# A change to a kernel

A Trainium2 kernel in Tile. Each change is traced through the code before it is run; then its result is given, and at the end why.

## The inputs

From the reference program:

~~~python
D_MODEL = 1024
BATCH = 1
SEQ = 256
DEPTH = 2
GRID_W = 64
CTX_LEN = 256
Q_BLOCK = 128
EPS = 1e-6
ROPE_THETA = 10000.0
A_HEADS = 6
A_KV_HEADS = 2
A_GROUP = A_HEADS // A_KV_HEADS
A_HEAD_DIM = 128
A_Q_WIDTH = A_HEADS * A_HEAD_DIM
A_KV_WIDTH = A_KV_HEADS * A_HEAD_DIM
B_GROUPS = 4
B_GROUP_DIM = 64
B_WIDTH = B_GROUPS * B_GROUP_DIM
EVEN_IN = A_Q_WIDTH + 2 * A_KV_WIDTH + B_WIDTH
EVEN_OUT = A_Q_WIDTH + B_WIDTH
EVEN_SPLIT = (A_Q_WIDTH, A_Q_WIDTH + A_KV_WIDTH, A_Q_WIDTH + 2 * A_KV_WIDTH)
C_HEADS = 8
C_QK_DIM = 64
C_V_DIM = 128
C_QK_WIDTH = C_HEADS * 2 * C_QK_DIM
C_V_WIDTH = C_HEADS * C_V_DIM
ODD_IN = 2 * C_QK_WIDTH + C_V_WIDTH
ODD_OUT = C_V_WIDTH
N_GROUPS = 4
EXPERTS_PER_GROUP = 4
N_EXPERTS = N_GROUPS * EXPERTS_PER_GROUP
TOP_K = 2
D_EXPERT = 512
kernel_name = "hybrid_gqa_fnet_diffattn_hmoe_dit"
_first_inputs = setup_inputs
_narrow_inputs = setup_inputs
~~~

The reference program's inputs, by name, type and shape:

~~~text
x: float32 [1, 256, 1024]
c: float32 [1, 1024]
ctx: float32 [1, 256, 1024]
c_ctx: float32 [1024]
w_ada: float32 [2, 1024, 6144]
b_ada: float32 [2, 6144]
w_in_even: float32 [1, 1024, 1536]
w_out_even: float32 [1, 1024, 1024]
a_q_gain: float32 [1, 128]
a_k_gain: float32 [1, 128]
b_gain: float32 [1, 4, 64]
w_in_odd: float32 [1, 1024, 3072]
w_out_odd: float32 [1, 1024, 1024]
c_lambda_q1: float32 [1, 64]
c_lambda_k1: float32 [1, 64]
c_lambda_q2: float32 [1, 64]
c_lambda_k2: float32 [1, 64]
c_head_gain: float32 [1, 128]
w_group: float32 [2, 1024, 4]
b_group: float32 [2, 4]
w_router: float32 [2, 1024, 16]
b_router: float32 [2, 16]
w_gate: float32 [2, 16, 1024, 512]
w_up: float32 [2, 16, 1024, 512]
w_down: float32 [2, 16, 512, 1024]
final_gain: float32 [1024]
~~~

## The kernel

This version passes the check below. Parts that the changes do not touch are left out, as marked.

~~~python
import math
from contextlib import ExitStack
import numpy as np
import concourse.bass as bass
import concourse.tile as tile
from concourse import mybir
from concourse._compat import with_exitstack
F32 = mybir.dt.float32
F32R = mybir.dt.float32r
BF16 = mybir.dt.bfloat16
I32 = mybir.dt.int32
AF = mybir.ActivationFunctionType
ALU = mybir.AluOpType
AX = mybir.AxisListType
P = 128
D = 1024
KT = 8
EPS = 1e-6
NE = 16
DE = 512
NFIX = 2
LAM_INIT = 0.8 - 0.6 * math.exp(-0.3)
CAPS = (
    (192, 192) + (128,) * 4 + (64,) * 8 + (128,) * NFIX,
    (192, 192) + (128,) * 2 + (64,) * 2 + (32,) * 8 + (128,) * NFIX,
)
PLAN = (
# ... lines 28 to 31 left out
MAXSLOTS = max(sum(c) for c in CAPS)
def bases(layer):
    return [sum(CAPS[layer][:r]) for r in range(NE)]
class Cols:
    def __init__(self):
        self.parts, self.at, self.n = [], {}, 0
    def add(self, name, a):
        a = np.asarray(a, np.float32).reshape(P, -1)
        self.at[name] = (self.n, self.n + a.shape[1])
        self.n += a.shape[1]
        self.parts.append(a)
    def array(self):
        return np.ascontiguousarray(np.concatenate(self.parts, axis=1))
# ... lines 45 to 54 left out
    def lay(a):
        return a.astype(np.float32).reshape(2, P, dim).transpose(1, 0, 2)
    return lay(cos), lay(sin)
def const_cols():
# ... lines 59 to 61 left out
    c.add("iota128", np.tile(np.arange(P), (P, 1)))
    small = []
    tok = np.stack([np.repeat(np.arange(P)[:, None], 4, 1), np.tile(np.arange(4) * P, (P, 1))], axis=2)
    c.add("tokid", tok)
    row = lambda v: np.tile(np.asarray(v, np.float32), (P, 1))
    c.add("iota16", row(np.arange(NE)))
    c.add("adj", row([-1e6 * (e + 1) if e < NFIX else NE - 1 - e for e in range(NE)]))
    for l in range(2):
        c.add(f"base{l}", row(bases(l)))
        c.add(f"cap{l}", row(CAPS[l]))
    c.add("first", row([4, 3, 2, 1]))
    return c
def rope_table(dim):
    return np.ascontiguousarray(np.concatenate(rope_cols(dim), axis=2))
# ... lines 76 to 88 left out
CC = const_cols()
DC = dft_cols()
SMALL = [("a_q_gain", 128), ("a_k_gain", 128), ("b_gain", 256), ("c_head_gain", 128),
         ("bias0", 20), ("bias1", 20), ("c_lambda_q1", 64), ("c_lambda_k1", 64), ("c_lambda_q2", 64),
         ("c_lambda_k2", 64)]
SMALL_AT = {}
_n = 0
# ... lines 96 to 98 left out
NSMALL = _n
@with_exitstack
def hybrid_kernel(ctx: ExitStack, tc: tile.TileContext, A: dict, dbg=None):
    nc = tc.nc
    V, S, T, G = nc.vector, nc.scalar, nc.tensor, nc.gpsimd
    pool = ctx.enter_context(tc.tile_pool(name="keep", bufs=1))
    RING = 3
    ring = ctx.enter_context(tc.tile_pool(name="ring", bufs=1))
    psum = ctx.enter_context(tc.tile_pool(name="psum", bufs=1, space=bass.MemoryType.PSUM))
    dram = ctx.enter_context(tc.tile_pool(name="scratch", bufs=1, space=bass.MemoryType.DRAM))
    more = {"at": 0, "pools": []}
    class Open:
        def __init__(self, name, side):
            self.cm = tc.tile_pool(name=name, bufs=1, side=side, reuse_waits="tile")
            self.pool = self.cm.__enter__()
        def tile(self, *a, **k):
            return self.pool.tile(*a, **k)
        def close(self):
            self.cm.__exit__(None, None, None)
    def left(name):
        return Open(name, "left")
    def right(name):
        return Open(name, "right")
    def piece(shape, name, wide=False):
        if wide:
            i = more["at"] % (RING + sum(n for _, n in more["plan"]))
            more["at"] += 1
            i -= RING
            for j, (key, n) in enumerate(more["plan"]):
                if 0 <= i < n:
                    return more[key].tile(shape, F32, name=name, tag="piece", bufs=n)
                i -= n
        return ring.tile(shape, F32, name=name, tag="piece", bufs=RING)
    def mm(name="mm"):
        return psum.tile([P, 512], F32, name=name, tag="mm", bufs=5)
    def tr(name="tr"):
        return psum.tile([P, 512], F32, name=name, tag="tr", bufs=2)
    def aux(name):
        return psum.tile([P, 512], F32, name=name, tag="aux", bufs=1)
    xt = pool.tile([P, 4, D], F32, name="xt")
    cvec = pool.tile([P, 2, KT], F32, name="cvec")
    S.dma_start(cvec[:, 0, :], A["c"].rearrange("o (p k) -> p (o k)", p=P))
    S.dma_start(cvec[:, 1, :], A["c_ctx"].rearrange("(p k) -> p k", p=P))
    for tb in range(4):
        src = A["x"] if tb < 2 else A["ctx"]
        r = (tb % 2) * P
        S.dma_start(xt[:, tb, :], src[0, r:r + P, :])
    cst = pool.tile([P, CC.n], F32, name="cst")
    G.dma_start(cst, A["consts"])
    bias = pool.tile([P, 40], F32, name="bias")
    G.dma_start(bias, A["small"][:, SMALL_AT["bias0"][0]:SMALL_AT["bias1"][1]].to_broadcast([P, 40]))
    def C(name):
        a, b = CC.at[name]
        return cst[:, a:b]
    def params(wk, names):
        out = {}
        for n in names:
            a, b = SMALL_AT[n]
            out[n] = wk.tile([P, b - a], F32, name=n)
            G.dma_start(out[n], A["small"][:, a:b].to_broadcast([P, b - a]))
        return out
    ident = C("ident")
    eps = pool.tile([P, 1], F32, name="eps")
    V.memset(eps, EPS)
    cs = pool.tile([P, KT, 32], F32, name="cs")
    V.memset(cs, 0.0)
    tri = pool.tile([P, P], BF16, name="tri")
    ones = pool.tile([P, P], BF16, name="ones")
    V.tensor_copy(tri, C("tri"))
    V.memset(ones, 1.0)
    tokid = pool.tile([P, 4, 2], BF16, name="tokid")
    V.tensor_copy(tokid, C("tokid").rearrange("p (t two) -> p t two", two=2))
    fold = pool.tile([P, 32], F32, name="fold")
    V.tensor_tensor(out=fold, in0=ident[:, 0:32], in1=ident[:, 32:64], op=ALU.add)
    V.tensor_tensor(out=fold, in0=fold, in1=ident[:, 64:96], op=ALU.add)
    V.tensor_tensor(out=fold, in0=fold, in1=ident[:, 96:128], op=ALU.add)
    wrt = [pool.tile([P, KT, 32], F32, name=f"wrt{l}") for l in range(2)]
    def load_router(l):
        V.memset(wrt[l], 0.0)
        G.dma_start(wrt[l][:, :, 0:4], A["w_group"][l].rearrange("(k p) g -> p k g", p=P))
        G.dma_start(wrt[l][:, :, 4:20], A["w_router"][l].rearrange("(k p) g -> p k g", p=P))
    lam = pool.tile([P, 8], F32, name="lam")
    hg = pool.tile([P, P], F32, name="hg")
    nlam = lam[:, 5:6]
    def make_lam(wk):
        prm = params(wk, ("c_lambda_q1", "c_lambda_k1", "c_lambda_q2", "c_lambda_k2", "c_head_gain"))
        lt = wk.tile([P, 2, 64], F32, name="lt")
        for i in range(2):
            V.tensor_tensor(out=lt[:, i, :], in0=prm[f"c_lambda_q{i + 1}"], in1=prm[f"c_lambda_k{i + 1}"], op=ALU.mult)
        V.reduce_sum(lam[:, 0:2], lt, axis=AX.X)
        S.activation(lam[:, 2:4], lam[:, 0:2], AF.Exp)
        V.tensor_tensor(out=lam[:, 4:5], in0=lam[:, 2:3], in1=lam[:, 3:4], op=ALU.subtract)
        V.tensor_scalar(lam[:, 5:6], lam[:, 4:5], LAM_INIT, -1.0, op0=ALU.add, op1=ALU.mult)
        V.tensor_scalar(hg, prm["c_head_gain"], 1.0 - LAM_INIT, None, op0=ALU.mult)
    h2d = dram.tile([512, D], F32, name="h2d")
    yd = dram.tile([MAXSLOTS, D], F32, name="yd")
    modd = [dram.tile([6, 2, D], F32, name=f"modd{l}") for l in range(2)]
    modc = [pool.tile([P, 2, KT, 2], F32, name=f"modc{l}") for l in range(2)]
    for v in range(2):
        S.activation(cs[:, :, v], cvec[:, v, :], AF.Silu)
    def split(hi, lo, src):
        S.copy(hi, src)
        V.tensor_tensor(out=lo, in0=src, in1=hi.bitcast(F32), op=ALU.subtract)
    def mm3(ps, a, b, start, stop):
        T.matmul(ps, a[0], b[0], start=start, stop=False)
        T.matmul(ps, a[1], b[0], start=False, stop=False)
        T.matmul(ps, a[0], b[1], start=False, stop=stop)
    ada_ps, ada_w, turn_b, brow = {}, {}, [0], []
    def ada_rooms(wk):
        for i in range(2):
            brow.append(wk.tile([P, 512], F32, name=f"brow{i}"))
            V.memset(brow[i], 0.0)
        brow.append(wk)
    def ada_load(l, pair, q, wide=False):
        w = piece([P, 2, 2048], "wada", wide)
        src = A["w_ada"][l].rearrange("(p k) n -> p k n", p=P)
        nc.sync.dma_start(w, src[:, 2 * q:2 * q + 2, 2048 * pair:2048 * pair + 2048])
        ada_w[l, pair, q] = w
    def ada_mm(l, pair, q):
        if q == 0:
            ada_ps[l, pair] = aux("ada")
        ps = ada_ps[l, pair]
        w = ada_w.pop((l, pair, q))
        for k in range(2):
            kt = 2 * q + k
            for j in range(4):
                T.matmul(ps[32 * j:32 * j + 32], cs[:, kt, :], w[:, k, 512 * j:512 * j + 512],
                         start=(kt == 0), stop=(kt == KT - 1))
        if q == 3:
            b = brow[turn_b[0] % 2]
            turn_b[0] += 1
# ... lines 230 to 232 left out
            m = brow[2].tile([P, 512], F32, name="mod", bufs=1)
# ... lines 234 to 249 left out
    def mod_row(dst, l, seg, v):
        G.dma_start(dst, modd[l][seg, v:v + 1, :].to_broadcast([P, D]))
    def ada_first_load(s):
        w = piece([P, KT, 2, 256], "wada0")
        src = A["w_ada"][0].rearrange("(p k) (g n) -> p k g n", p=P, g=6)
        nc.sync.dma_start(w, src[:, :, 0:2, 256 * s:256 * s + 256])
        ada_w["first", s] = w
    b0 = {}
    def first_bias(wk):
        b = b0[0] = wk.tile([P, 4, P], F32, name="b0")
        b0[1] = wk
        V.memset(b, 0.0)
        rows = A["b_ada"][0:1, 0:2048].rearrange("o (g s h n) -> (o g) h s n", g=2, s=4, h=2)
        for g in range(2):
            for v in range(2):
                G.dma_start(b[64 * g + v:64 * g + 64:32], rows[g])
    def ada_first(s):
# ... lines 267 to 272 left out
        m = b0[1].tile([P, P], F32, name="mod0", bufs=2)
        V.tensor_tensor(out=m, in0=ps[:, 0:128], in1=b0[0][:, s, :], op=ALU.add)
# ... lines 275 to 279 left out
    def rstd_of(dst, ss, n, tmp):
        S.activation(tmp, ss, AF.Sqrt, bias=eps, scale=1.0 / n)
        V.reciprocal(dst, tmp)
    def row_rstd(xn, ss, tb):
        S.activation(xn, xt[:, tb, :], AF.Square, accum_out=ss[:, 0:1])
        rstd_of(ss[:, 2:3], ss[:, 0:1], D, ss[:, 1:2])
# ... lines 286 to 296 left out
        V.tensor_tensor(out=dst.rearrange("p (h d) -> p h d", h=nh), in0=src.rearrange("p (h d) -> p h d", h=nh),
                        in1=cos[:, None, :].to_broadcast([P, nh, dim]), op=ALU.mult)
        V.tensor_tensor(out=dst, in0=dst, in1=t, op=ALU.add)
    def load_cols(name, src, c0, n=512):
        w = piece([P, KT, n], name)
        nc.sync.dma_start(w, src.rearrange("(k p) n -> p k n", p=P)[:, :, c0:c0 + n])
        return w
    def project(wk, hT, groups, tick):
        AHEAD = 2
        flat = [(g, kt) for g in groups for kt in range(KT)]
        parts, ps = {}, {}
        for i in range(len(flat) + AHEAD):
            if i < len(flat):
# ... lines 310 to 312 left out
                wh = wk.tile([P, 512], F32R, name="wh", bufs=AHEAD + 1)
                wl = wk.tile([P, 512], F32R, name="wl", bufs=AHEAD + 1)
                split(wh, wl, w[:, kt, :])
                parts[i] = (wh, wl)
            if i >= AHEAD:
                (w, tbs, before, done), kt = flat[i - AHEAD]
                if kt == 0:
                    ps = {tb: mm() for tb in tbs}
                b = parts.pop(i - AHEAD)
                for tb in tbs:
                    c = slice(128 * tb, 128 * tb + 128)
                    mm3(ps[tb], (hT[0][:, kt, c], hT[1][:, kt, c]), b, kt == 0, kt == KT - 1)
                if kt == KT - 1:
                    done(ps)
                tick()
    def out_project(wk, yT, w, g1, tbs, hook, done):
        for h in range(2):
            sp = []
            for kt in range(KT):
                sp.append([wk.tile([P, 512], F32R, name=f"wo{i}", bufs=KT) for i in range(2)])
            for n, tb in enumerate(tbs):
                ps = mm()
                for kt in range(KT):
                    if n == 0:
                        split(sp[kt][0], sp[kt][1], w[h][:, kt, :])
                    c = slice(128 * tb, 128 * tb + 128)
                    mm3(ps, (yT[0][:, kt, c], yT[1][:, kt, c]), sp[kt], kt == 0, kt == KT - 1)
                t = wk.tile([P, 512], F32, name="rs", bufs=2)
                V.tensor_tensor(out=t, in0=ps, in1=g1[tb // 2][:, 512 * h:512 * h + 512], op=ALU.mult)
                xs = xt[:, tb, 512 * h:512 * h + 512]
                V.tensor_tensor(out=xs, in0=xs, in1=t, op=ALU.add)
                if h == 1:
                    done(tb)
                hook(h, n)
    def layer_even(fill):
        keep = left("even")
        qT = keep.tile([P, 6, 512], F32, name="qT")
        kT = keep.tile([P, 2, 512], F32, name="kT")
        vs = keep.tile([P, 4, 256], F32, name="vs")
        gs = keep.tile([P, 4, 256], F32, name="gs")
        ada_rooms(keep)
        wk = right("proj")
        w_a = piece([P, KT, 512], "win")
        for s in range(4):
            ada_first_load(s)
            src = A["w_in_even"][0].rearrange("(k p) n -> p k n", p=P)
            nc.sync.dma_start(w_a[:, 2 * s:2 * s + 2, :], src[:, 2 * s:2 * s + 2, 512:1024])
        w_b = load_cols("win", A["w_in_even"][0], 0)
        w_c = load_cols("win", A["w_in_even"][0], 1024)
        prm = params(wk, ("a_q_gain", "a_k_gain", "b_gain"))
        first_bias(wk)
        rt = wk.tile([P, 2, 256], F32, name="rt")
        G.dma_start(rt, A["rope_e"])
        hT = [wk.tile([P, KT, 512], F32R, name=f"hT{i}") for i in range(2)]
        xT = wk.tile([P, KT, 512], F32, name="xT")
        for tb in range(4):
            xn = wk.tile([P, D], F32, name="xn", bufs=2)
            ss = wk.tile([P, 4], F32, name="ss", bufs=2)
            row_rstd(xn, ss, tb)
            V.tensor_scalar(xn, xt[:, tb, :], ss[:, 2:3], None, op0=ALU.mult)
            for half in range(2):
                pt = tr()
                for j in range(4):
                    kt = 4 * half + j
                    T.transpose(pt[:, 128 * j:128 * j + 128], xn[:, 128 * kt:128 * kt + 128], ident)
                dst = xT[:, 4 * half:4 * half + 4, 128 * tb:128 * tb + 128]
                (V.tensor_copy if half else S.copy)(dst, pt.rearrange("p (k t) -> p k t", k=4))
        def modulate(kt):
            if kt % 2 == 0:
                ada_first(kt // 2)
            for v in range(2):
                a = xT[:, kt, 256 * v:256 * v + 256]
                V.tensor_scalar(a, a, modc[0][:, 1, kt, v:v + 1], modc[0][:, 0, kt, v:v + 1],
                                op0=ALU.mult, op1=ALU.add)
            split(hT[0][:, kt, :], hT[1][:, kt, :], xT[:, kt, :])
        late = []
        def tick():
            if late:
                late.pop(0)()
        def interleave(first, second):
            for i, f in enumerate(first):
                late.append(f)
                if i:
                    late.append(second[i - 1])
            late.append(second[-1])
        def qk_done(names):
            def done(ps):
                qs = {}
                for tb in ps:
                    qs[tb] = wk.tile([P, 512], F32, name="qn", bufs=4)
                    S.copy(qs[tb], ps[tb])
                def norm(tb):
                    qn = qs[tb]
                    sq = wk.tile([P, 512], F32, name="sq", tag="w2k", bufs=3)
                    s4 = wk.tile([P, 12], F32, name="s4", bufs=2)
# ... lines 408 to 411 left out
                    for j, (kind, _) in enumerate(names):
                        c = slice(128 * j, 128 * j + 128)
                        V.scalar_tensor_tensor(qn[:, c], qn[:, c], s4[:, 8 + j:9 + j],
                                               prm["a_q_gain" if kind == "q" else "a_k_gain"],
                                               op0=ALU.mult, op1=ALU.mult)
                    if tb < 2:
                        qs[tb] = wk.tile([P, 512], F32, name="qr", bufs=2)
                        rope(lambda n: wk.tile([P, 512], F32, name=n, tag="w2k", bufs=3), qs[tb], qn, tb, 4, 128, rt)
                def turn(tb):
                    pt = tr()
                    for j in range(4):
                        c = slice(128 * j, 128 * j + 128)
                        T.transpose(pt[:, c], qs[tb][:, c], ident)
                    n = len([k for k, _ in names if k == "q"])
                    i0 = names[0][1]
                    S.copy(qT[:, i0:i0 + n, 128 * tb:128 * tb + 128],
                           pt[:, :128 * n].rearrange("p (h t) -> p h t", h=n))
                    if n < 4:
                        V.tensor_copy(kT[:, :, 128 * tb:128 * tb + 128],
                                      pt[:, 128 * n:].rearrange("p (h t) -> p h t", h=2))
                interleave([lambda tb=tb: norm(tb) for tb in ps], [lambda tb=tb: turn(tb) for tb in ps])
            return done
        def vf_done(ps):
            fs = {}
            for tb in ps:
                fs[tb] = wk.tile([P, 512], F32, name="qn", bufs=4)
                S.copy(fs[tb], ps[tb])
            def norm(tb):
                V.tensor_copy(vs[:, tb, :], fs[tb][:, 0:256])
                s4 = wk.tile([P, 12], F32, name="s4", bufs=2)
                sq = wk.tile([P, 512], F32, name="sq", tag="w2k", bufs=3)
                S.activation(sq[:, 0:256], fs[tb][:, 256:512], AF.Square)
                V.reduce_sum(s4[:, 0:4], sq[:, 0:256].rearrange("p (h d) -> p h d", h=4), axis=AX.X)
                rstd_of(s4[:, 8:12], s4[:, 0:4], 64, s4[:, 4:8])
                for j in range(4):
                    c = slice(64 * j, 64 * j + 64)
                    V.scalar_tensor_tensor(gs[:, tb, c], fs[tb][:, 256 + 64 * j:320 + 64 * j], s4[:, 8 + j:9 + j],
                                           prm["b_gain"][:, c], op0=ALU.mult, op1=ALU.mult)
            for tb in ps:
                late.append(lambda tb=tb: norm(tb))
        steps = [0]
        def ticks():
            tick()
            steps[0] += 1
            if steps[0] > KT and steps[0] % 2 == 1:
                fill()
        tbs = (0, 1, 2, 3)
        project(wk, hT, [(w_a, tbs, modulate, qk_done([("q", 4), ("q", 5), ("k", 0), ("k", 1)])),
                         (w_b, tbs, None, qk_done([("q", i) for i in range(4)])),
                         (w_c, tbs, None, vf_done)], ticks)
        while late:
            tick()
        wk.close()
        yp = right("yT")
        yT = [yp.tile([P, KT, 512], F32R, name=f"yT{i}") for i in range(2)]
        def put(k, c0, ps, n):
            split(yT[0][:, k, c0:c0 + n], yT[1][:, k, c0:c0 + n], ps)
        wk = left("att")
        make_lam(wk)
        dft = wk.tile([P, DC.n], F32, name="dft")
        G.dma_start(dft, A["dft"])
        units = [(v, kvh, h, qb) for v in range(2) for kvh in (1, 0) for h in range(3) for qb in range(2)]
        es_, pTs = {}, {}
        def keys(v):
            return (0, 4) if v == 0 else (2, 2)
        def scores(i):
            v, kvh, h, qb = units[i]
            kb0, nkb = keys(v)
            nk = 128 * nkb
            q0 = 256 * v + 128 * qb
            ps = mm("sc")
            T.matmul(ps[:, :nk], qT[:, 3 * kvh + h, q0:q0 + 128], kT[:, kvh, 128 * kb0:128 * kb0 + nk],
                     start=True, stop=True)
            a = wk.tile([P, 4], F32, name="a", bufs=5)
            V.reduce_max(a[:, 0:1], ps[:, :nk], axis=AX.X)
            V.tensor_scalar(a[:, 1:2], a[:, 0:1], -(128.0 ** -0.5), None, op0=ALU.mult)
            e = wk.tile([P, 512], F32, name="e", bufs=4)
            S.activation(e[:, :nk], ps[:, :nk], AF.Exp, bias=a[:, 1:2], scale=128.0 ** -0.5,
                         accum_out=a[:, 2:3])
            V.reciprocal(a[:, 3:4], a[:, 2:3])
            V.tensor_scalar(e[:, :nk], e[:, :nk], a[:, 3:4], None, op0=ALU.mult)
            es_[i] = e
        def turned(i):
            v, kvh, h, qb = units[i]
            kb0, nkb = keys(v)
            nk = 128 * nkb
            if qb == 0:
                pTs[i // 2] = wk.tile([P, 4, 256], F32, name="pT", bufs=3)
            e = es_.pop(i)
            pt = tr()
            for kb in range(nkb):
                T.transpose(pt[:, 128 * kb:128 * kb + 128], e[:, 128 * kb:128 * kb + 128], ident)
            dst = pTs[i // 2][:, :nkb, 128 * qb:128 * qb + 128]
            (V.tensor_copy if qb else S.copy)(dst, pt[:, :nk].rearrange("p (k t) -> p k t", k=nkb))
        def values(i):
            v, kvh, h, qb = units[2 * i]
            kb0, nkb = keys(v)
            pT = pTs.pop(i)
            po = mm("av")
            for kb in range(nkb):
                T.matmul(po[:, :256], vs[:, kb0 + kb, 128 * kvh:128 * kvh + 128], pT[:, kb, :],
                         start=(kb == 0), stop=(kb == nkb - 1))
            put(3 * kvh + h, 256 * v, po[:, :256], 256)
        def fourier(v):
            ab = wk.tile([P, 2, 512], F32, name="ab", bufs=1)
# ... lines 517 to 519 left out
            for half in range(2):
                ps = mm("fa")
                for kb in range(2):
                    T.matmul(ps, gs[:, 2 * v + kb, 128 * half:128 * half + 128], cs_[:, kb, :],
                             start=(kb == 0), stop=(kb == 1))
                (V.tensor_copy if half else S.copy)(ab[:, half, :], ps)
            yield
            for half in range(2):
# ... lines 528 to 552 left out
    def layer_odd(fill, combine, close_moe):
        wk = right("proj")
        rt = wk.tile([P, 2, 128], F32, name="rt")
        G.dma_start(rt, A["rope_o"])
        hT = [wk.tile([P, KT, 512], F32R, name=f"hT{i}") for i in range(2)]
        def prepare(tb):
            v = tb // 2
            combine(tb)
            xn = wk.tile([P, D], F32, name="xn", bufs=2)
            ss = wk.tile([P, 4], F32, name="ss", bufs=2)
            row_rstd(xn, ss, tb)
            S.activation(xn, xt[:, tb, :], AF.Copy, scale=ss[:, 2:3])
            hf = wk.tile([P, KT, P], F32, name="hf", bufs=2)
# ... lines 566 to 582 left out
        def open_keep():
            close_moe()
            kp["pool"] = keep = left("odd")
            kp["qT"] = keep.tile([P, 8, 2, 256], F32, name="qT")
            kp["kT"] = keep.tile([P, 8, 512], F32, name="kT")
            kp["vs"] = keep.tile([P, 4, D], F32, name="vs")
            G.memset(kp["qT"], 0.0)
# ... lines 590 to 592 left out
        def tick():
            if late:
                late.pop(0)()
            if "pool" in kp:
                fill()
        def v_done(half):
            def done(ps):
                for tb in ps:
                    (S.copy if tb % 2 else V.tensor_copy)(kp["vs"][:, tb, 512 * half:512 * half + 512], ps[tb])
            return done
        def qk_done(kind, half):
            def done(ps):
                qs = {}
                for tb in ps:
                    qs[tb] = wk.tile([P, 512], F32, name="qn", bufs=4)
                    S.copy(qs[tb], ps[tb])
                def turned(tb):
                    qn = qs[tb]
                    if tb < 2:
                        qs[tb] = wk.tile([P, 512], F32, name="qr", bufs=2)
                        rope(lambda n: wk.tile([P, 512], F32, name=n, bufs=2), qs[tb], qn, tb, 8, 64, rt)
                def turn(tb):
# ... lines 615 to 620 left out
                    if kind == "k":
                        (V.tensor_copy if tb % 2 else S.copy)(kp["kT"][:, 4 * half:4 * half + 4, t0:t0 + 128], pv)
                    else:
                        for m in range(2):
                            r = slice(64 * m, 64 * m + 64)
                            (V.tensor_copy if m else S.copy)(kp["qT"][r, 4 * half:4 * half + 4, m, t0:t0 + 128], pv[r])
                tbs = list(ps)
                for i, tb in enumerate(tbs):
# ... lines 629 to 644 left out
        yT = [yp.tile([P, KT, 256], F32R, name=f"yT{i}") for i in range(2)]
        wk = left("att")
        units = [(qb, h) for qb in range(2) for h in range(8)]
        es_, dTs, os_ = {}, {}, {}
        def scores(i):
            qb, h = units[i]
            a = wk.tile([P, 8], F32, name="a", bufs=4)
# ... lines 652 to 659 left out
            for m in range(2):
                e = wk.tile([P, 512], F32, name="e", bufs=6)
# ... lines 662 to 667 left out
        def turned(i):
            e = es_.pop(i)
            pt = tr()
            for kb in range(4):
                T.transpose(pt[:, 128 * kb:128 * kb + 128], e[:, 128 * kb:128 * kb + 128], ident)
            dTs[i] = wk.tile([P, 4, P], F32, name="dT", bufs=3)
            S.copy(dTs[i], pt.rearrange("p (k t) -> p k t", k=4))
        def values(i):
            qb, h = units[i]
            if h == 0:
                os_[qb] = yp.tile([P, 8, P], F32, name="o", bufs=2)
            dT = dTs.pop(i)
            po = mm("av")
            for kb in range(4):
                T.matmul(po[:, :128], dT[:, kb, :], vs[:, kb, 128 * h:128 * h + 128], start=(kb == 0), stop=(kb == 3))
            S.copy(os_[qb][:, h, :], po[:, :128])
        def head_norm(qb):
            o = os_[qb]
            sq = wk.tile([P, 8, P], F32, name="osq", bufs=1)
            S.activation(sq, o, AF.Square)
            b = wk.tile([P, 24], F32, name="b", bufs=2)
            V.reduce_sum(b[:, 0:8], sq, axis=AX.X)
            rstd_of(b[:, 16:24], b[:, 0:8], 128, b[:, 8:16])
            for h in range(8):
                V.scalar_tensor_tensor(o[:, h, :], o[:, h, :], b[:, 16 + h:17 + h], hg, op0=ALU.mult, op1=ALU.mult)
        def head_turn(qb):
            for half in range(2):
                pt = tr()
                for j in range(4):
                    T.transpose(pt[:, 128 * j:128 * j + 128], os_[qb][:, 4 * half + j, :], ident)
                c = (slice(None), slice(4 * half, 4 * half + 4), slice(128 * qb, 128 * qb + 128))
                split(yT[0][c], yT[1][c], pt.rearrange("p (k t) -> p k t", k=4))
# ... lines 700 to 718 left out
    def unit_plan(l):
        base, units = bases(l), []
        for kind, *rs in PLAN[l]:
            if kind == "w":
                blocks = [[(base[r], 128, j)] for j, r in enumerate(rs)]
                blocks.append([(base[r] + 128, 64, j) for j, r in enumerate(rs)])
            else:
                blocks = [[(base[r], 128 // len(rs), j) for j, r in enumerate(rs)]]
            units.append((rs, blocks))
        return units
    class Experts:
        def __init__(self, l):
            self.l, self.w, self.regs, self.perm = l, {}, {}, None
            self.todo = [(r, which) for rs, _ in unit_plan(l) for which in range(3) for r in rs]
        def issue(self, n=None, queue=None):
            n = len(self.todo) if n is None else n
            for r, which in self.todo[:n]:
                self.load(r, which, queue or nc.sync)
            del self.todo[:n]
        def load(self, r, which, queue):
            if r >= NE - NFIX:
                pick = lambda a: a[self.l, r - (NE - NFIX)]
            else:
                if r not in self.regs:
                    self.regs[r] = nc.sync.value_load(self.perm[0:1, r:r + 1], min_val=0, max_val=NE - 1)
                reg = self.regs[r]
                pick = lambda a: a[self.l, bass.ds(reg, 1)].rearrange("o r n -> (o r) n")
            self.w[r, which] = weights(pick, which, lambda s, n: piece(s, n, True), queue)
    def weights(pick, which, place, queue):
        w = place([P, KT, 512] if which < 2 else [P, 4, D], "we")
        queue.dma_start(w, pick(A[("w_gate", "w_up", "w_down")[which]]).rearrange("(k p) n -> p k n", p=P))
        return w
    def moe(l, ntb, experts, yp, yT, finish, w_o, after_loads):
        NT = 128 * ntb
# ... lines 753 to 756 left out
        lg = rt.tile([P, ntb, 20], F32, name="lg")
        wk = right("out")
        g1, rows = [], []
        for v in range(nv):
            g1.append(wk.tile([P, D], F32, name="g1", bufs=nv))
            mod_row(g1[v], l, 2, v)
        for v in range(nv):
            rows.append(wk.tile([P, 2, D], F32, name="rows", bufs=1))
# ... lines 765 to 768 left out
        def h2_make(tb):
            xn = h2[tb] = wk.tile([P, D], F32, name="xn", bufs=2)
            ss = wk.tile([P, 4], F32, name="ss", bufs=2)
            row_rstd(xn, ss, tb)
            V.scalar_tensor_tensor(xn, xt[:, tb, :], ss[:, 2:3], rows[tb // 2][:, 0, :], op0=ALU.mult, op1=ALU.mult)
            V.tensor_tensor(out=xn, in0=xn, in1=rows[tb // 2][:, 1, :], op=ALU.add)
            G.dma_start(h2d[128 * tb:128 * tb + 128, :], xn)
        def h2_logits(tb):
# ... lines 777 to 779 left out
            hT = wk.tile([P, KT, P], F32, name="h2T", bufs=1)
            for half in range(2):
                pt = tr()
                for j in range(4):
                    kt = 4 * half + j
                    T.transpose(pt[:, 128 * j:128 * j + 128], xn[:, 128 * kt:128 * kt + 128], ident)
                (V.tensor_copy if half else S.copy)(hT[:, 4 * half:4 * half + 4, :],
                                                    pt.rearrange("p (k t) -> p k t", k=4))
            pl = tr("lgT")
# ... lines 789 to 791 left out
            lT = wk.tile([P, P], F32, name="lT", bufs=2)
            S.copy(lT, pl[:, :P])
            T.matmul(pr[0][:, 32 * tb:32 * tb + 32], lT, fold, start=True, stop=True)
        def hook(h, n):
            if h == 0 and n == 0 and finish:
                finish()
            if h == 1 and n >= 1:
                h2_logits(tbs[n - 1])
# ... lines 800 to 802 left out
        V.tensor_tensor(out=lg, in0=pr[0][:, :32 * ntb].rearrange("p (t c) -> p t c", c=32)[:, :, 0:20],
                        in1=bl[:, None, :].to_broadcast([P, ntb, 20]), op=ALU.add)
# ... lines 805 to 808 left out
        def tl(shape, name, dt=F32):
            return rt.tile([P] + shape, dt, name=name)
        bc = lambda a, s: a.to_broadcast([P] + s)
        first = C("first")[:, None, :]
        def first_hot(name, d):
            o = tl([ntb, 4], name)
            V.scalar_tensor_tensor(o, d, 0.0, bc(first, [ntb, 4]), op0=ALU.is_ge, op1=ALU.mult)
            m = tl([ntb, 1], name + "m")
            V.reduce_max(m, o, axis=AX.X)
            V.tensor_tensor(out=o, in0=o, in1=bc(m, [ntb, 4]), op=ALU.is_equal)
            return o
        g = lg[:, :, 0:4]
        el = lg[:, :, 4:20].rearrange("p t (g j) -> p t g j", g=4)
        m = tl([ntb, 1], "gm")
        V.reduce_max(m, g, axis=AX.X)
        d = tl([ntb, 4], "gd")
        V.tensor_tensor(out=d, in0=g, in1=bc(m, [ntb, 4]), op=ALU.subtract)
        eg = tl([ntb, 4], "eg")
        S.activation(eg, d, AF.Exp)
        oh = first_hot("goh", d)
        es4 = tl([ntb, 4, 4], "es4")
        V.tensor_tensor(out=es4, in0=el, in1=bc(oh[:, :, :, None], [ntb, 4, 4]), op=ALU.mult)
        es = tl([ntb, 4], "es")
        V.reduce_sum(es, es4.rearrange("p t g j -> p t j g"), axis=AX.X)
        m1 = tl([ntb, 1], "em")
        V.reduce_max(m1, es, axis=AX.X)
        V.tensor_tensor(out=es, in0=es, in1=bc(m1, [ntb, 4]), op=ALU.subtract)
        oh1 = first_hot("eo1", es)
        V.scalar_tensor_tensor(es, oh1, -3.0e38, es, op0=ALU.mult, op1=ALU.add)
        m2 = tl([ntb, 1], "em2")
        V.reduce_max(m2, es, axis=AX.X)
        p2 = tl([ntb, 1], "p2")
        S.activation(p2, m2, AF.Exp)
        V.tensor_tensor(out=es, in0=es, in1=bc(m2, [ntb, 4]), op=ALU.subtract)
        oh2 = first_hot("eo2", es)
        M = []
        for i, o in enumerate((oh1, oh2)):
            mk = tl([ntb, 4, 4], f"M{i}")
            V.tensor_tensor(out=mk, in0=bc(oh[:, :, :, None], [ntb, 4, 4]), in1=bc(o[:, :, None, :], [ntb, 4, 4]),
                            op=ALU.mult)
            M.append(mk.rearrange("p t g j -> p t (g j)"))
        Mb = tl([ntb, NE], "Mb", BF16)
        V.tensor_tensor(out=Mb, in0=M[0], in1=M[1], op=ALU.add)
        pp = aux("pos")
        for tb in range(ntb):
            T.matmul(pp[:, 128:144], ones, Mb[:, tb, :], start=(tb == 0), stop=(tb == ntb - 1))
        for tb in range(ntb):
            for i in range(tb):
                T.matmul(pp[:, 16 * tb:16 * tb + 16], ones, Mb[:, i, :], start=(i == 0), stop=False)
            T.matmul(pp[:, 16 * tb:16 * tb + 16], tri, Mb[:, tb, :], start=(tb == 0), stop=True)
        fx = tl([ntb, NFIX], "fx")
        V.scalar_tensor_tensor(fx, pp[:, :16 * ntb].rearrange("p (t e) -> p t e", e=NE)[:, :, 0:NFIX], 1.0,
                               Mb[:, :, 0:NFIX], op0=ALU.add, op1=ALU.mult)
        units = unit_plan(l)
        flat = [b for _, bl_ in units for b in bl_]
        un = right("units")
        xg, xTs = {}, {}
        def fetch_rows(i, hots):
            ps = aux("tok")
            for tb in range(ntb):
                for k in range(hots[0]):
                    o = un.tile([P, P], BF16, name="oh", bufs=4)
                    hots[1](o, tb, k)
                    T.matmul(ps[:, 0:2], o, tokid[:, tb, :], start=(tb == 0 and k == 0),
                             stop=(tb == ntb - 1 and k == hots[0] - 1))
            ix = un.tile([P, 1], I32, name="ix", bufs=3)
            with nc.allow_low_precision("whole numbers below 512"):
                V.reduce_sum(ix, ps[:, 0:2], axis=AX.X)
            t = un.tile([P, D], F32, name="xg", bufs=4)
            G.indirect_dma_start(out=t, out_offset=None, in_=h2d[0:NT, :],
                                 in_offset=bass.IndirectOffsetOnAxis(ap=ix[:, 0:1], axis=0))
            xg[i] = t
        for e in range(NFIX):
            fetch_rows(e, (1, lambda o, tb, k: V.tensor_scalar(o, C("iota128"), 1.0, fx[:, tb, e:e + 1], op0=ALU.add,
                                                               op1=ALU.is_equal)))
        fetched = [NFIX]
        experts.issue(len([1 for r, _ in experts.todo if r >= NE - NFIX]), G)
        key = tl([NE], "key")
        V.scalar_tensor_tensor(key, pp[:, 128:144], 16.0, C("adj"), op0=ALU.mult, op1=ALU.add)
        pos = tl([ntb, NE], "pos")
        S.copy(pos, pp[:, :16 * ntb].rearrange("p (t e) -> p t e", e=NE))
        sq = [NE, NE]
        cmp = tl(sq, "cmp")
        V.tensor_tensor(out=cmp, in0=bc(key[:, None, :], sq), in1=bc(key[:, :, None], sq), op=ALU.is_gt)
        rank = tl([NE], "rank")
        V.reduce_sum(rank, cmp, axis=AX.X)
        ro = tl(sq, "ro")
        V.tensor_tensor(out=ro, in0=bc(rank[:, None, :], sq), in1=bc(C("iota16")[:, :, None], sq), op=ALU.is_equal)
        V.tensor_tensor(out=cmp, in0=ro, in1=bc(C("iota16")[:, None, :], sq), op=ALU.mult)
        perm = tl([NE], "perm", I32)
        with nc.allow_low_precision("whole numbers below 16"):
            V.reduce_sum(perm, cmp, axis=AX.X)
        bs = {}
        roT = ro.rearrange("p r e -> p e r")
        for nm in ("base", "cap"):
            t = tl(sq, "cmp_" + nm)
            V.tensor_tensor(out=t, in0=roT, in1=bc(C(f"{nm}{l}")[:, None, :], sq), op=ALU.mult)
            bs[nm] = tl([NE], nm)
            V.reduce_sum(bs[nm], t, axis=AX.X)
        valid = tl([ntb, NE], "valid")
        V.tensor_tensor(out=valid, in0=pos, in1=bc(bs["cap"][:, None, :], [ntb, NE]), op=ALU.is_lt)
        sl = tl([ntb, NE], "sl")
        V.tensor_tensor(out=sl, in0=pos, in1=bc(bs["base"][:, None, :], [ntb, NE]), op=ALU.add)
        V.scalar_tensor_tensor(sl, sl, 1.0, valid, op0=ALU.add, op1=ALU.mult)
        slot, gate, ridx = [], [], []
        tmp = tl([2, ntb, NE], "tmp")
        for i in range(2):
            V.scalar_tensor_tensor(tmp[:, i], sl, -1.0, M[i], op0=ALU.add, op1=ALU.mult)
        slots = tl([2, ntb], "slots")
        V.reduce_sum(slots, tmp, axis=AX.X)
        slot = [slots[:, i, :] for i in range(2)]
        def fetch(i):
            def hot(o, tb, k):
                c = 0
                for s0, n, _ in flat[i]:
                    V.tensor_scalar(o[:, c:c + n], C("iota128")[:, 0:n], float(s0), slot[k][:, tb:tb + 1],
                                    op0=ALU.add, op1=ALU.is_equal)
                    c += n
            fetch_rows(i, (2, hot))
        def x_turn(i):
            xTs[i] = un.tile([P, KT, P], F32, name="xTb", bufs=3)
            x = xg.pop(i)
            for half in range(2):
                pt = tr()
                for j in range(4):
                    kt = 4 * half + j
                    T.transpose(pt[:, 128 * j:128 * j + 128], x[:, 128 * kt:128 * kt + 128], ident)
                S.copy(xTs[i][:, 4 * half:4 * half + 4, :], pt.rearrange("p (k t) -> p k t", k=4))
        first_of, n = [], 0
        for _, bl_ in units:
            first_of.append(n)
            n += len(bl_)
        first_of.append(n)
        def fetch_to(i):
            while fetched[0] < min(i, n):
                fetch(fetched[0])
                fetched[0] += 1
        gsum = tl([ntb, 1], "gsum")
        V.reduce_sum(gsum, eg, axis=AX.X)
        den = tl([ntb, 1], "den")
        V.scalar_tensor_tensor(den, p2, 1.0, gsum, op0=ALU.add, op1=ALU.mult)
        w1 = tl([ntb, 1], "w1")
        V.reciprocal(w1, den)
        w2 = tl([ntb, 1], "w2")
        V.tensor_tensor(out=w2, in0=w1, in1=p2, op=ALU.mult)
        wts = (w1, w2)
        for i in range(2):
            gt = tl([ntb, 1], f"gate{i}")
            V.scalar_tensor_tensor(gt, slot[i][:, :, None], 0.0, wts[i], op0=ALU.is_ge, op1=ALU.mult)
            ri = tl([ntb, 1], f"ridx{i}", I32)
            V.tensor_scalar(ri, slot[i][:, :, None], 0.0, None, op0=ALU.max)
            gate.append(gt)
            ridx.append(ri)
        cnt_over = tl([NE], "cnt_over")
        V.scalar_tensor_tensor(cnt_over, pp[:, 128:144], 1.0, bs["cap"], op0=ALU.mult, op1=ALU.is_gt)
        ovf = tl([1], "ovf")
        V.reduce_max(ovf, cnt_over, axis=AX.X)
        ovi = tl([1], "ovi", I32)
        V.tensor_copy(ovi, ovf)
        experts.perm = perm
        experts.issue()
        after_loads()
        x_turn(0)
        for ui, (rs, blocks) in enumerate(units):
            b0_, b1_ = first_of[ui], first_of[ui + 1]
            ws = [[experts.w[r, which] for r in rs] for which in range(3)]
            sgs = {}
            for which in range(2):
                for bi in range(b0_, b1_):
                    ps = mm("gu")
                    for kt in range(KT):
                        c = 0
                        for _, n_, j in flat[bi]:
                            T.matmul(ps[c:c + n_], xTs[bi][:, kt, c:c + n_], ws[which][j][:, kt, :],
                                     start=(kt == 0), stop=(kt == KT - 1))
                            c += n_
                    if which == 0:
                        sgs[bi] = un.tile([P, DE], F32, name="sg", bufs=3)
                        S.activation(sgs[bi], ps, AF.Silu)
                        fetch_to(b1_ + 4)
                    else:
                        for q in range(2):
                            c = slice(256 * q, 256 * q + 256)
                            V.tensor_tensor(out=sgs[bi][:, c], in0=sgs[bi][:, c], in1=ps[:, c], op=ALU.mult)
                        xTs.pop(bi)
            nxt = list(range(first_of[ui + 1], first_of[ui + 2])) if ui + 1 < len(units) else []
            for bi in range(b0_, b1_):
                if nxt:
                    x_turn(nxt.pop(0))
                if bi == b1_ - 1:
                    while nxt:
                        x_turn(nxt.pop(0))
                aT = un.tile([P, 4, P], F32, name="aT", bufs=2)
                def a_turn(q):
                    pt = tr()
                    for f in range(2):
                        c = 256 * q + 128 * f
                        T.transpose(pt[:, 128 * f:128 * f + 128], sgs[bi][:, c:c + 128], ident)
                    V.tensor_copy(aT[:, 2 * q:2 * q + 2, :], pt[:, 0:256].rearrange("p (k t) -> p k t", k=2))
                a_turn(0)
                y = un.tile([P, D], F32, name="y", bufs=2)
# ... lines 1010 to 1019 left out
                for h in range(2):
                    (S.copy if h else V.tensor_copy)(y[:, 512 * h:512 * h + 512], ps[h])
                c = 0
                for s0, n_, _ in flat[bi]:
                    S.dma_start(yd[s0:s0 + n_, :], y[c:c + n_, :])
                    c += n_
        g2 = more["M"].tile([P, nv, D], F32, name="g2", tag="piece", bufs=more["plan"][0][1])
# ... lines 1027 to 1029 left out
        with tc.If(rv > 0):
            over = rt.tile([P, ntb, NE], F32, name="over")
            V.tensor_scalar(over, valid, -1.0, 1.0, op0=ALU.mult, op1=ALU.add)
            rest = rt.tile([P, ntb, NE], F32, name="rest")
            t2 = rt.tile([P, ntb, NE], F32, name="rest2")
            V.tensor_tensor(out=rest, in0=M[0], in1=bc(wts[0], [ntb, NE]), op=ALU.mult)
            V.tensor_tensor(out=t2, in0=M[1], in1=bc(wts[1], [ntb, NE]), op=ALU.mult)
            V.tensor_tensor(out=rest, in0=rest, in1=t2, op=ALU.add)
            V.tensor_tensor(out=rest, in0=rest, in1=over, op=ALU.mult)
            restd = dram.tile([NE, P, ntb], F32, name=f"restd{l}")
            nc.sync.dma_start(restd.rearrange("e p t -> p t e"), rest)
            with tc.For_i(0, NE, 1) as e:
                pick = lambda a: a[l, bass.ds(e, 1)].rearrange("o r n -> (o r) n")
                ws = [weights(pick, i, lambda s, n: more["E"].tile(s, F32, name=n, tag="piece", bufs=more["plan"][1][1]),
                              nc.sync)
                      for i in range(3)]
                rc = rt.tile([P, ntb], F32, name="rc")
                nc.sync.dma_start(rc, restd[bass.ds(e, 1)].rearrange("o p t -> (o p) t"))
                for tb in range(ntb):
                    xr = un.tile([P, D], F32, name="xg", bufs=4)
                    nc.sync.dma_start(xr, h2d[128 * tb:128 * tb + 128, :])
                    xT_ = un.tile([P, KT, P], F32, name="xTb", bufs=3)
                    for half in range(2):
                        pt = tr()
                        for j in range(4):
                            kt = 4 * half + j
                            T.transpose(pt[:, 128 * j:128 * j + 128], xr[:, 128 * kt:128 * kt + 128], ident)
                        S.copy(xT_[:, 4 * half:4 * half + 4, :], pt.rearrange("p (k t) -> p k t", k=4))
                    gu = []
                    for which in range(2):
# ... lines 1060 to 1063 left out
                    sg = un.tile([P, DE], F32, name="sg", bufs=3)
# ... lines 1065 to 1069 left out
                    aT = un.tile([P, 4, P], F32, name="aT", bufs=2)
                    V.tensor_copy(aT, pt.rearrange("p (k t) -> p k t", k=4))
                    for h in range(2):
# ... lines 1073 to 1075 left out
                        t = un.tile([P, DE], F32, name="sg", bufs=3)
# ... lines 1077 to 1083 left out
        def combine(tb):
            ya = []
            for k in range(2):
                t = tail.tile([P, D], F32, name="yg", bufs=4)
                G.indirect_dma_start(out=t, out_offset=None, in_=yd[0:sum(caps), :],
                                     in_offset=bass.IndirectOffsetOnAxis(ap=ridx[k][:, tb, :], axis=0))
                ya.append(t)
            S.activation(ya[0], ya[0], AF.Copy, scale=gate[0][:, tb, :])
            V.scalar_tensor_tensor(ya[1], ya[1], gate[1][:, tb, :], ya[0], op0=ALU.mult, op1=ALU.add)
            V.tensor_tensor(out=ya[1], in0=ya[1], in1=g2[:, tb // 2, :], op=ALU.mult)
            V.tensor_tensor(out=xt[:, tb, :], in0=xt[:, tb, :], in1=ya[1], op=ALU.add)
        def close():
            tail.close()
            rt.close()
            more["M"].close()
        return combine, close
    def open_more(m, e):
        more["plan"] = [("M", m), ("E", e)]
        more["at"] = 0
        more["M"] = left("more")
# ... lines 1104 to 1106 left out
    def load_out(name):
        for c0 in (0, 512):
            w_out.append(load_cols("wo", A[name][0], c0))
    def fill0():
        if todo:
            k = todo.pop(0)
            ada_load(*k)
            ada_mm(*k)
            return True
        if not w_out:
            load_out("w_out_even")
            return True
        return False
# ... lines 1120 to 1124 left out
    def after0():
        for c0 in (1024, 1536, 0):
            w_odd.append(load_cols("wi", A["w_in_odd"][0], c0))
# ... lines 1128 to 1133 left out
    def fill1():
        if loads1:
            loads1.pop(0)()
            return True
        return False
# ... lines 1139 to 1143 left out
    wk = right("fin")
    fg = wk.tile([P, D], F32, name="fg")
    G.dma_start(fg, A["final_gain"][None, :].to_broadcast([P, D]))
    for tb in range(2):
        combine(tb)
    for tb in range(2):
        xn = wk.tile([P, D], F32, name="xn", bufs=2)
        ss = wk.tile([P, 4], F32, name="ss", bufs=2)
# ... lines 1152 to 1156 left out
_BIG = ["x", "c", "ctx", "c_ctx", "w_ada", "w_in_even", "w_out_even", "w_in_odd", "w_out_odd", "w_group", "w_router",
        "w_gate", "w_up", "w_down", "final_gain", "b_ada"]
def lay_out(inputs):
    g = {k: np.ascontiguousarray(np.asarray(v)) for k, v in inputs.items()}
    arrays = {k: g[k] for k in _BIG}
    b = np.concatenate([g["b_group"], g["b_router"]], axis=1)
    flat = {k: g[k].reshape(-1) for k, _ in SMALL if k in g}
    flat["bias0"], flat["bias1"] = b[0], b[1]
    arrays["small"] = np.ascontiguousarray(np.concatenate([flat[k] for k, _ in SMALL])[None, :])
    arrays["consts"] = CC.array()
    arrays["dft"] = DC.array()
    arrays["rope_e"], arrays["rope_o"] = rope_table(128), rope_table(64)
    return arrays
def kernel(**inputs):
# ... lines 1171 to 1175 left out
    for name, a in lay_out(inputs).items():
        arrays[f"in_{name}_dram"] = a
        A[name] = nc.dram_tensor(f"in_{name}_dram", a.shape, mybir.dt.from_np(a.dtype), kind="ExternalInput").ap()
    A["out"] = nc.dram_tensor("out_0_dram", (1, 256, D), F32, kind="ExternalOutput").ap()
# ... lines 1180 to 1184 left out
~~~

## The check

Each version is built for the chip and then run in the instruction-level simulator with its race detector on. The run must end, and the outputs must be finite and agree with the reference within bounds. A version can fail by a data race, a semaphore race, a deadlock, NaN or inf, wrong values, a read of memory that it has not written, or a refusal by the build. The simulator fills memory that was never written with NaN and refuses most reads of bytes that still belong to an earlier tile. Tile gives a tile its slot at its first write; tiles of one tag take their slots in the order in which the code first writes them, while other ready work may be reordered; a deadlock over slots is found when the kernel is built. The race detector takes semaphore waits and drains, with what follows from them, as order. Queue order serves between TensorE's matmuls and transposes, except in the row-tile case below; on another engine it does not order a compute instruction's write after an earlier compute instruction's read, whatever the distance. It also counts as data races, when nothing orders them, two engines on one PSUM bank and 32-partition quadrant, reads included; two matmuls from different row tiles of one tiling mode into one bank and quadrant; and two Pool instructions in which different Q7 cores both read or both write the same 16 partitions, the cores being counted from each operand's start partition. A wait on an engine's compute instruction covers its earlier compute instructions. Most reads of SBUF or PSUM bytes last written under another tensor's name are refused, padding included.

## Change 1, to the kernel above

~~~diff
--- before.py
+++ after.py
@@ -180,8 +180,7 @@
     lam = pool.tile([P, 8], F32, name="lam")
     hg = pool.tile([P, P], F32, name="hg")
     nlam = lam[:, 5:6]
-    def make_lam(wk):
-        prm = params(wk, ("c_lambda_q1", "c_lambda_k1", "c_lambda_q2", "c_lambda_k2", "c_head_gain"))
+    def make_lam(wk, prm):
         lt = wk.tile([P, 2, 64], F32, name="lt")
         for i in range(2):
             V.tensor_tensor(out=lt[:, i, :], in0=prm[f"c_lambda_q{i + 1}"], in1=prm[f"c_lambda_k{i + 1}"], op=ALU.mult)
@@ -359,7 +358,8 @@
             nc.sync.dma_start(w_a[:, 2 * s:2 * s + 2, :], src[:, 2 * s:2 * s + 2, 512:1024])
         w_b = load_cols("win", A["w_in_even"][0], 0)
         w_c = load_cols("win", A["w_in_even"][0], 1024)
-        prm = params(wk, ("a_q_gain", "a_k_gain", "b_gain"))
+        prm = params(wk, ("a_q_gain", "a_k_gain", "b_gain", "c_lambda_q1", "c_lambda_k1", "c_lambda_q2",
+                          "c_lambda_k2", "c_head_gain"))
         first_bias(wk)
         rt = wk.tile([P, 2, 256], F32, name="rt")
         G.dma_start(rt, A["rope_e"])
@@ -461,13 +461,13 @@
                          (w_c, tbs, None, vf_done)], ticks)
         while late:
             tick()
+        make_lam(wk, prm)
         wk.close()
         yp = right("yT")
         yT = [yp.tile([P, KT, 512], F32R, name=f"yT{i}") for i in range(2)]
         def put(k, c0, ps, n):
             split(yT[0][:, k, c0:c0 + n], yT[1][:, k, c0:c0 + n], ps)
         wk = left("att")
-        make_lam(wk)
         dft = wk.tile([P, DC.n], F32, name="dft")
         G.dma_start(dft, A["dft"])
         units = [(v, kvh, h, qb) for v in range(2) for kvh in (1, 0) for h in range(3) for qb in range(2)]
@@ -856,9 +856,11 @@
             for i in range(tb):
                 T.matmul(pp[:, 16 * tb:16 * tb + 16], ones, Mb[:, i, :], start=(i == 0), stop=False)
             T.matmul(pp[:, 16 * tb:16 * tb + 16], tri, Mb[:, tb, :], start=(tb == 0), stop=True)
+        seen = tl([144], "seen")
+        V.tensor_copy(seen, pp[:, 0:144])
+        pos, count = seen[:, :16 * ntb].rearrange("p (t e) -> p t e", e=NE), seen[:, 128:144]
         fx = tl([ntb, NFIX], "fx")
-        V.scalar_tensor_tensor(fx, pp[:, :16 * ntb].rearrange("p (t e) -> p t e", e=NE)[:, :, 0:NFIX], 1.0,
-                               Mb[:, :, 0:NFIX], op0=ALU.add, op1=ALU.mult)
+        V.scalar_tensor_tensor(fx, pos[:, :, 0:NFIX], 1.0, Mb[:, :, 0:NFIX], op0=ALU.add, op1=ALU.mult)
         units = unit_plan(l)
         flat = [b for _, bl_ in units for b in bl_]
         un = right("units")
@@ -884,9 +886,7 @@
         fetched = [NFIX]
         experts.issue(len([1 for r, _ in experts.todo if r >= NE - NFIX]), G)
         key = tl([NE], "key")
-        V.scalar_tensor_tensor(key, pp[:, 128:144], 16.0, C("adj"), op0=ALU.mult, op1=ALU.add)
-        pos = tl([ntb, NE], "pos")
-        S.copy(pos, pp[:, :16 * ntb].rearrange("p (t e) -> p t e", e=NE))
+        V.scalar_tensor_tensor(key, count, 16.0, C("adj"), op0=ALU.mult, op1=ALU.add)
         sq = [NE, NE]
         cmp = tl(sq, "cmp")
         V.tensor_tensor(out=cmp, in0=bc(key[:, None, :], sq), in1=bc(key[:, :, None], sq), op=ALU.is_gt)
@@ -960,7 +960,7 @@
             gate.append(gt)
             ridx.append(ri)
         cnt_over = tl([NE], "cnt_over")
-        V.scalar_tensor_tensor(cnt_over, pp[:, 128:144], 1.0, bs["cap"], op0=ALU.mult, op1=ALU.is_gt)
+        V.scalar_tensor_tensor(cnt_over, count, 1.0, bs["cap"], op0=ALU.mult, op1=ALU.is_gt)
         ovf = tl([1], "ovf")
         V.reduce_max(ovf, cnt_over, axis=AX.X)
         ovi = tl([1], "ovi", I32)
~~~

### Trace

1. Hunks in order.
- Hunk 1: `make_lam` takes `prm` as an argument; its own `params` call is removed.
- Hunk 2: five more parameter tiles (four of [128, 64], one of [128, 128], fp32) are loaded by `G.dma_start` into the `proj` pool.
- Hunks 3 and 4: `make_lam(wk, prm)` moves before `wk.close()` of `proj`; `lt` moves from `att` to `proj`.
- Hunk 5: new SBUF tile `seen` [128, 144] fp32 in `rt`, filled by `V.tensor_copy(seen, pp[:, 0:144])` from the PSUM tile `pp` (tag `aux`, one slot). `pos` and `count` become views of it; `fx` reads `pos`.
- Hunk 6: `key` reads `count`; the tile `pos` and its `S.copy` are removed.
- Hunk 7: `cnt_over` reads `count`.

2. Parameters. Are all keys present when `make_lam` reads them? `params` loops over the eight names; each is in `SMALL`, and each tile gets `name=n`, so each has a slot of its own. Each tile is written whole by its DMA with `to_broadcast([P, b - a])`. `prm` is assigned once in the printed part of `layer_even`, and the call stands before `wk.close()`. Tile makes the VectorE reads wait on the DMAs. The keys `a_q_gain`, `a_k_gain` and `b_gain` are still in the tuple for `norm`.

3. Space in `proj`. Growth per partition: 4 × 256 bytes, 512 for `c_head_gain`, 512 for `lt`, which is 2,048 bytes. `att` shrinks by the same amount. `seen` adds 576 bytes and `pos` gives back 256 or 128. The growth is small, and the total cannot be formed, since tiles of `rope`, `ada_first` and `ada_mm` lie partly in lines left out. A refusal for space remains possible but does not follow from printed lines.

4. `make_lam` at its new place. `lt[:, i, :]` is written for i = 0 and 1, then reduced into `lam[:, 0:2]`; Exp gives `lam[:, 2:4]`; then columns 4 and 5 follow. Every read column is written first. `lam` and `hg` live in `keep`, so closing `proj` does not release them, and `hg` is read in `head_norm` of the odd layer. The instruction sequence is unchanged, only earlier, and all operands are SBUF tiles starting at partition 0.

5. Who writes `pp`? `pp = aux("pos")` is [128, 512] fp32, one bank. The first loop writes `pp[:, 128:144]`, with `start` at tb = 0, accumulating over `ntb` blocks. The second loop writes `pp[:, 16 * tb:16 * tb + 16]`:
- tb = 0: one matmul with `tri`, columns 0 to 15.
- tb = 1: `ones` with i = 0, then `tri`, columns 16 to 31.
- tb = 2: columns 32 to 47.
- tb = 3: columns 48 to 63.
The calls of `moe` are left out. `xt` has 4 token blocks and `h2d` has 512 rows, so `ntb` is at most 4. In the odd layer `yT` has 256 columns and the final loop combines two blocks, which points to `ntb` = 2 there. Written columns: 0 to 63 and 128 to 143 at most in layer 0; 0 to 31 and 128 to 143 in layer 1. No other printed line writes `pp`, and the lines from `pp = aux("pos")` to the new copy are printed in full.

6. What does the new copy read? `pp[:, 0:144]` covers columns 0 to 143 on all 128 partitions. With `ntb` = 4, columns 64 to 127 (bytes 256 to 511 of each partition's bank) were never written under the name `pos`. The old reads were `pp[:, :16 * ntb]` and `pp[:, 128:144]`, exactly the written ranges, so the gap was never touched.

7. Does `start=True` fill the gap? The Trainium skill, PSUM — Partial Sum Buffer, states that a first matmul clears the written-bits over the whole bank but not the data, and that bytes it does not write keep their old contents. Columns 64 to 127 therefore hold what was there before.

8. What was there before? `aux` has `bufs=1`, so all its tiles share one slot. In `ada_mm`, `ada_ps[l, pair] = aux("ada")` is written by `T.matmul(ps[32 * j:32 * j + 32], ...)` with 512 moving columns, j = 0 to 3: all 128 partitions, all 512 columns. `fill0` calls `ada_mm` through `fill()` in `ticks` during the layer-0 projection, ahead of the first `moe`. The allocation of `pr` is left out; whether it also uses this slot is not shown. Either way the last writer of columns 64 to 127 is a tile other than `pos`. The check refuses most reads of bytes last written under another tensor's name, and whether the copied values are used later plays no part in that rule. The copy in layer 0 meets this on every schedule.

9. Values, had the read been allowed. `pos` takes `seen[:, :16 * ntb]`, `count` takes `seen[:, 128:144]`; both map to written columns at the same offsets. Columns 64 to 127 of `seen` have no reader. If they held `ada` products they would be finite, so neither NaN nor a wrong output would follow. The `key`, `valid`, `sl` and `cnt_over` results equal the old ones.

10. The removed `S.copy`. Its waits go with it: ScalarE after the matmuls on `pp`, serialisation against VectorE's reads of that bank, and VectorE's wait on it before `valid`. Now `valid` and `sl` read `seen`, written by VectorE, and Tile tracks that read after write. Only TensorE and one VectorE copy touch `pp`, and the copy depends on the matmuls, so two engines do not meet on the bank.

11. Slot order on `aux`. `fetch_rows` allocates `aux("tok")` in the same slot and needs `pp` released. The only read of `pp` is now the copy, which precedes `fx` and every `tok` matmul; it depends on nothing from `tok`. The slot is freed earlier than before, so no cycle is added. A fp32 `tensor_copy` from PSUM to SBUF on VectorE has one PSUM input and is legal; `fx` now has two SBUF inputs, both from partition 0.

12. Weighing. The parameter move closes in steps 2 and 4, with a small unresolved chance of a space refusal at build time, which would come first if it occurred. Races and deadlock close in steps 10 and 11. The certain fault is `V.tensor_copy(seen, pp[:, 0:144])` reading columns 64 to 127 of the `aux` bank, which `pos` never writes and which still hold an earlier tile's data. The forecast is a refused read in the first `moe` call.

Verdict before the run: it reads memory that it has not written, or goes out of bounds (chance of passing: 4 in 100).

### Result

The version read memory that it had not written, or went out of bounds.

~~~text
RuntimeError: Attempt to read data for psum tensor pos_2293 (id: 132) accessed memory that's potentially conflicting with
  - lg_2074 (line 137, id: 117)
~~~

## Trying a fix

Steps 6 and 8 found this fault: `pos_2293` is `aux("pos")`, and `lg_2074`, an earlier tile allocated at line 137, likely the left-out `pr`, still owns the gap columns. The copy must read only written ranges; narrowing it keeps `seen`, whereas filling PSUM adds pointless work.

~~~diff
--- before.py
+++ after.py
@@ -858,5 +858,6 @@
             T.matmul(pp[:, 16 * tb:16 * tb + 16], tri, Mb[:, tb, :], start=(tb == 0), stop=True)
         seen = tl([144], "seen")
-        V.tensor_copy(seen, pp[:, 0:144])
+        V.tensor_copy(seen[:, :16 * ntb], pp[:, :16 * ntb])
+        V.tensor_copy(seen[:, 128:144], pp[:, 128:144])
         pos, count = seen[:, :16 * ntb].rearrange("p (t e) -> p t e", e=NE), seen[:, 128:144]
         fx = tl([ntb, NFIX], "fx")
~~~

The two copies read `pp[:, :16 * ntb]` and `pp[:, 128:144]`, which the matmuls write whole, for either value of `ntb`. The views `pos` and `count` cover just those columns of `seen`, so its unwritten middle has no reader. One VectorE instruction is added, no space, and both copies precede every `tok` matmul. What remains is a race or value fault hidden by the early stop, perhaps from the moved `make_lam`; that is unlikely. Chance of passing: 94 in 100.

The patched version passed the check.

The pass confirms that the refusal is gone and, together with it, that the rest of change 1, the moved `make_lam` included, holds under the check; no run tested that part alone, and the patched version was not run on a chip. The patch cures the fault: the stale columns are no longer read. It gives up only the single wide copy. Naming `pr` was a guess at left-out lines, marked likely.

## Why change 1 failed

The deciding rule is the check's: most reads of bytes last written under another tensor's name are refused, this VectorE copy's among them, whether or not the values are used. The kernel before the change was protected because it read only `pp[:, :16 * ntb]` and `pp[:, 128:144]`. Only the checker objects: the Trainium skill, PSUM — Partial Sum Buffer, states that unwritten bytes keep their old data and stay readable, and no line reads those columns of `seen` (not run on a chip).

The trace in hindsight. Step 6 decided it, and the written ranges in step 5 hold. Step 1 miscounts the hunks: the diff has six, the move of the `make_lam` call is hunk 3 alone, and what it calls hunks 5 to 7 are hunks 4 to 6; its account of the contents holds. Step 8 leaned on `ada` as the earlier writer and left `pr` open, its allocation being left out; the message names another tile, likely `pr[0]`, so the hypothetical `ada` products of step 9 were not the contents. Step 5 inferred `ntb` without the left-out calls of `moe`; the gap exists for any `ntb` up to 4. The message does not name the layer forecast in step 12. The space doubt of step 3 is settled: the build accepted the failing version, whose run reached the copy, and the patched version too.

To carry over. When several reads of a PSUM tile are merged into one wide copy, list the partitions and columns written under that tile's name, by whichever engine, and check that the copy's range has no gap; `start=True` clears written-bits, not data.
